# A change to a kernel

A Trainium2 kernel in raw Bass. Each change is traced through the code before it is run; then its result is given, and at the end why.

## The inputs

From the reference program:

~~~python
D_MODEL = 1024
BATCH = 1
SEQ = 256
DEPTH = 2
HEAD_DIM = 64
N_HEADS = 16
D_MIX = N_HEADS * HEAD_DIM
N_HEADS_A = 8
N_KV_A = 2
WINDOW = 128
N_HEADS_B = 4
MOBA_BLOCK = 256
MOBA_TOPK = 3
N_HEADS_C = 4
C_KV_LATENT = 128
N_IDX_HEADS = 4
IDX_DIM = 64
DSA_TOPK = 256
D_FF = 2816
N_BUCKETS = 32
MAX_DISTANCE = 128
RMS_EPS = 1e-6
Q_BLOCK = 128
A_Q = N_HEADS_A * HEAD_DIM
A_KV = N_KV_A * HEAD_DIM
B_QKV = N_HEADS_B * HEAD_DIM
C_Q = N_HEADS_C * HEAD_DIM
C_QIDX = N_IDX_HEADS * IDX_DIM
COL_SIZES = (A_Q, A_KV, A_KV, B_QKV, B_QKV, B_QKV, C_Q, C_KV_LATENT, C_QIDX, IDX_DIM, N_IDX_HEADS)
D_IN = A_Q + 2 * A_KV + 3 * B_QKV + C_Q + C_KV_LATENT + C_QIDX + IDX_DIM + N_IDX_HEADS
N_MIXERS = 2
N_CONV_LAYERS = (DEPTH + 1) // 2
N_ATTN_LAYERS = DEPTH // 2
CONV_WIDTH = 31
HEAD_DIM_2 = D_MODEL // N_HEADS
D_ATTN = N_HEADS * HEAD_DIM_2
BLOCK_Q = 128
LN_EPS = 1e-5
_first_inputs = second_inputs
_narrow_inputs = second_inputs
ATTN_WIDTH = N_HEADS * HEAD_DIM
def setup_inputs(seed=0):
    out = dict(first_inputs(seed))
    for name, value in second_inputs(seed + 1).items():
        if name != "x":
            out[name + "_2"] = value
    for name, value in third_inputs(seed + 2).items():
        if name != "x":
            out[name + "_3"] = value
    return out
def setup_inputs(seed=0):
    import zlib
    import numpy as np
    out = dict(_drawn_inputs(seed))
    spreads = {}
    factors = {'l0_attn_norm_3': 8.0,
     'l0_w_in_3': 3.757,
     'l0_cmp_pe_k_3': 8.0,
     'l0_cmp_w1_k_3': 8.0,
     'l0_cmp_w2_k_3': 8.0,
     'l0_cmp_pe_v_3': 64.0,
     'l0_cmp_w1_v_3': 8.0,
     'l0_cmp_w2_v_3': 7.749,
     'l0_w_out_3': 3.55,
     'l0_ffn_norm_3': 8.0,
     'l0_peer_wq_3': 8.0,
     'l0_peer_keys_3': 8.0,
     'l0_peer_u_3': 8.0,
     'l0_peer_v_3': 8.0,
     'l1_attn_norm_3': 8.0,
     'l1_w_in_3': 3.092,
     'l1_f_bias_3': 64.0,
     'l1_w_out_3': 3.064,
     'l1_ffn_norm_3': 22.883,
     'l1_peer_wq_3': 8.0,
     'l1_peer_keys_3': 8.0,
     'l1_peer_u_3': 8.0,
     'l1_peer_v_3': 8.0,
     'final_norm_3': 7.846}
    for name, (base, spread) in spreads.items():
        noise = np.random.default_rng([zlib.crc32(name.encode()), seed]).standard_normal(out[name].shape)
        drawn = base * np.exp(spread * noise) if base else spread * noise
        out[name] = __import__('jax').numpy.asarray(drawn.astype(out[name].dtype))
    for name, factor in factors.items():
        out[name] = (out[name] * factor).astype(out[name].dtype)
    return out
~~~

## The kernel

This version passes the check below. Parts that the changes do not touch are left out, as marked.

~~~python
import itertools
import math
from contextlib import ExitStack
import numpy as np
import concourse.bass as bass
from concourse import mybir
F32 = mybir.dt.float32
F32R = mybir.dt.float32r
U32 = mybir.dt.uint32
BF16 = mybir.dt.bfloat16
ALU = mybir.AluOpType
ACT = mybir.ActivationFunctionType
AX_X = mybir.AxisListType.X
P = 128
T = 256
TT = T // P
D = 1024
DC = D // P
HD = 64
NH = 16
# ... lines 21 to 24 left out
BANK = 512
# ... lines 26 to 33 left out
NKEYS = 128
PH = 8
TOPK = 16
NSEL = PH * TOPK
ROUNDS = NKEYS // 2
HALF = ROUNDS // 2
# ... lines 40 to 45 stand in the diff
    nf = np.maximum(n, 1).astype(np.float32)
    large = 16 + (np.log(nf / np.float32(16)) / np.float32(math.log(128 / 16)) * np.float32(16)).astype(np.int32)
    return np.where(n < 16, n, np.minimum(large, 31))
def constants():
# ... lines 50 to 63 left out
    half = np.float32(HD // 2)
# ... lines 65 to 71 left out
    c["iota"] = np.tile(np.arange(P)[None, :], (P, 1))
    u = np.arange(384)
    dist = 255 - u
    for name, valid in (("hotA", (dist >= 0) & (dist < 128)), ("hotB", dist >= 0)):
        hot = np.zeros((33, 384))
        hot[np.where(valid, t5_bucket(dist), 32), u] = 1.0
# ... lines 78 to 86 left out
CONST_AT = {}
# ... lines 88 to 108 left out
class Signal:
    def __init__(self, ctx, nc, name, step=1):
        self.sem = ctx.enter_context(nc.semaphore(name))
        self.step, self.count, self.start = step, 0, 0
    def up(self):
        self.count += self.step
        return self.sem
    def at(self, n):
        return self.start + n * self.step
    def later(self, n):
        self.count += n * self.step
class Views:
    pass
class Machine:
    def __init__(self, nc, dram, out, ctx, plan):
        self.nc, self.dram, self.out, self.plan = nc, dram, out, plan
        self.signals = []
        at = -(-nc.sbuf_base // 64) * 64
        end = nc.sbuf_usable_end // 64 * 64
        def sbuf(name, width, dt=F32, alias=None):
            nonlocal at
            place = at if alias is None else alias
            if alias is None:
                at += -(-4 * width // 64) * 64
            assert place + 4 * width <= end, (name, place, width)
            return nc.alloc_sbuf_tensor_at(name, [P, width], dt, offset=place)[:, :]
        def signal(name, step=1):
            self.signals.append(Signal(ctx, nc, name, step))
# ... lines 137 to 142 stand in the diff
        self.low = [sbuf(f"slab_low{i}", SLAB, F32R, place) for i, place in enumerate(places)]
        self.high = [sbuf(f"slab_high{i}", SLAB, F32R) for i in range(PARTS)]
        self.x = sbuf("x", DC * T).rearrange("p (c t) -> p c t", t=T)
        self.h = sbuf("h_parts", DC * 2 * T, F32R).rearrange("p (c a t) -> p c a t", a=2, t=T)
        self.consts = sbuf("consts", CONST_W)
        self.vectors = sbuf("vectors", VEC_W)
        self.room_words = (end - at) // 64 * 16
        room_end = at + 4 * self.room_words
        self.room = sbuf("room", self.room_words)
        self.hidden = sbuf("hidden_parts", HIDDEN_W, F32R, room_end - 4 * HIDDEN_W).rearrange("p (c a t) -> p c a t", a=2, t=T)
        self.taken = 0
# ... lines 154 to 163 left out
        self.up_scaled, self.gated, self.multiplied = signal("up_scaled"), signal("gated"), signal("multiplied")
# ... lines 165 to 194 left out
            signal(f"cmp_{n}") for n in ("scored", "shifted", "exped", "normed"))
        self.cmp_turned, self.cmp_settled, self.cmp_valued, self.cmp_collected = (
            signal(f"cmp_{n}") for n in ("turned", "settled", "valued", "collected"))
        self.gained, self.tabled, self.vc_scaled = signal("gained"), signal("tabled"), signal("vc_scaled")
# ... lines 199 to 205 stand in the diff
        self.taken = 0
        self.first_pair = {"ffn": 0, None: 0, "mixer_one": 2, "conv": 2}.get(before, 1)
        self.sum_pair = 1 if self.first_pair == 2 else 3
        self.sum_bank = self.banks[1 if before == "ffn" and stage != "ffn" else 2 * self.sum_pair + 1]
# ... lines 210 to 213 left out
    def const(self, name):
        at, width, rows = CONST_AT[name]
        return self.consts[0:rows, at:at + width]
    def vec(self, name, k=0, n=1):
        at = VEC_AT[name][0]
        return self.vectors[:, at + k:at + k + n]
    def carve(self, *dims, dt=None):
        width = math.prod(dims)
        view = self.room[:, self.taken:self.taken + width]
        self.taken += width
        assert self.taken <= self.room_words, self.taken
        view = view if dt is None else view.bitcast(dt)
        names = "abcd"[:len(dims)]
        if len(dims) == 1:
            return view
        return view.rearrange(f"p ({' '.join(names)}) -> p {' '.join(names)}", **dict(zip(names, dims)))
# ... lines 230 to 241 left out
    k.taken = k.room_words - HIDDEN_W - 16 - 2 * 384 - NH * T
    v = Views()
    v.table, v.line_a, v.line_b, v.raw_bias = k.carve(16), k.carve(384), k.carve(384), k.carve(NH, T)
    k.taken = 0
# ... lines 246 to 253 left out
    v.seconds, v.both, v.acts = k.carve(2, 2, T), k.carve(2, 2, T), k.carve(2, T)
# ... lines 255 to 259 left out
def mixer_one_views(k):
# ... lines 261 to 264 left out
    mark = k.taken
    v.square = k.carve(DC, T)
    k.taken = mark
# ... lines 268 to 299 left out
    for (name, _, kind), place in zip(MIXER_JOBS, places):
# ... lines 301 to 306 left out
def conv_views(k):
# ... lines 308 to 310 left out
    mark = k.taken
    v.square = k.carve(DC, T)
    k.taken = mark
    v.centred_square = k.carve(DC, T)
    v.squares, v.rstd = k.carve(2, T), k.carve(T)
    v.spread = k.carve(DC, 4, T + STEPS)
# ... lines 317 to 327 left out
    k.taken = 3 * DC * T
    v.h = k.carve(DC, T)
    norm_views(k, v)
    k.taken = 0
# ... lines 332 to 371 left out
def nsa_views(k):
# ... lines 373 to 379 left out
    v.gates, v.scales = k.carve(2, 48), k.carve(TT)
    v.raws, v.sines, v.cos, v.sin = k.carve(2, 2, T), k.carve(2, 2, T), k.carve(T), k.carve(T)
    mark = k.taken
    v.o = k.carve(DC, T)
    k.taken = mark
# ... lines 385 to 389 left out
    mark = k.taken
    v.blocks = k.carve(2, 2, 32, 32)
    k.taken = mark
# ... lines 393 to 407 left out
    for pair in range(NP):
        for i in range(TT):
            for branch, (kk, vv) in enumerate(((v.ks, v.vs), (v.kw, v.vw))):
                v.items.append(dict(
                    tile=i, pair=pair, q=v.q[:, pair, :], k=kk[:, pair // 4, :],
                    v=lambda e, kt, vv=vv, g=2 * (pair // 4): vv[:, kt, (g + e) * HD:(g + e + 1) * HD],
                    gate=v.gates[:, i, NH * (branch + 1) + 2 * pair:NH * (branch + 1) + 2 * pair + 2],
                    bias=k.const("causal")[:, P - i * P:T].unsqueeze(1).to_broadcast([P, 2, P * (i + 1)]), scale=v.scales[:, i:i + 1],
                    first=branch == 0, last=branch == 1, whole=TT * pair + i, diagonal=True))
# ... lines 417 to 419 left out
def peer_views(k):
    v = Views()
    v.hidden = k.carve(2 * HALF + 2 * EXTRA, T)
    end = k.taken
    k.taken = 0
    v.h = k.carve(DC, T)
    norm_views(k, v)
    k.taken = 2 * HALF * T
    v.keys, v.s, v.cand = k.carve(2 * PH, P), k.carve(PH, 4, P), k.carve(2, TT, 256)
    assert k.taken <= end
    k.taken = end
    v.slots = k.carve(3, T)
    mark = k.taken
# ... lines 433 to 440 stand in the diff
    v.part, v.ranks, v.small = k.carve(4, TOPK, dt=U32), k.carve(4, TOPK), k.carve(TT, 3, PH)
    v.tops = [v.chosen[:, i, 2, :].rearrange("p (h j) -> p h j", h=PH) for i in range(TT)]
    v.seq = peer_order()
    v.up_at = [v.seq.index(("up", r)) for r in range(ROUNDS)]
    v.down_at = [v.seq.index(("down", r)) for r in range(ROUNDS)]
    late = HALF + EXTRA
    v.place = [2 * r if r < late else 2 * (r - late) for r in range(ROUNDS)]
    windows = 2 * EXTRA - 4
    v.batches = [range(BATCHES * (s - 2) // windows, BATCHES * (s - 1) // windows) if 2 <= s < 2 + windows else range(0) for s in range(2 * EXTRA)]
    return v
def peer_order():
    late = HALF + EXTRA
    order = [("query", j) for j in range(PH)] + [("up", r) for r in range(late)]
    for r in range(ROUNDS):
        order += [("down", r)] + [("up", r + late)] * (r + late < ROUNDS)
# ... lines 456 to 460 left out
class TensorE:
# ... lines 462 to 491 left out
        bank = k.sum_bank
# ... lines 493 to 501 left out
    def project_slab(self, n, bank, by_token=0):
# ... lines 503 to 506 left out
        for half in range(2):
# ... lines 508 to 538 left out
    def ffn(self, v, first):
        k, nc = self.k, self.k.nc
        self.stage_enters(False)
        for f in range(FC):
# ... lines 543 to 554 left out
            if f == 0:
                firsts = [[part.rearrange("p (a k n) -> p a k n", a=2, k=DC) for part in self.take()] for _ in range(2)]
# ... lines 557 to 603 left out
    def mixer_one(self, v, l):
# ... lines 605 to 622 left out
        for tick in range(MIXER_TICKS):
# ... lines 624 to 649 left out
            if 9 <= tick < 13:
# ... lines 651 to 654 left out
                for m in (2 * (tick - 9), 2 * (tick - 9) + 1):
                    rows = slice(HD * (m % 4 % 2), HD * (m % 4 % 2) + HD)
# ... lines 657 to 659 left out
                    nc.tensor.matmul(k.banks[6 + m % 2][:, 0:keys], v.qi[rows, m % 4 // 2, m // 4 * P:(m // 4 + 1) * P],
                                     v.qi[rows, 2, 0:keys], start=True, stop=True).then_inc(k.dotted.up())
# ... lines 662 to 720 left out
        mm = nc.tensor.matmul(k.banks[7][:, 0:T], k.const("ones"), v.v[:, c, :], start=(c == 0), stop=(c == DC - 1), skip_group_check=True)
# ... lines 722 to 729 left out
    def stick(self, v):
# ... lines 731 to 735 left out
        for part in range(2):
            for n in range(NP):
                hd = part * NP + n
                rows = slice(HD * (hd % 2), HD * (hd % 2) + HD)
# ... lines 740 to 754 left out
            for pair in range(NP // 2):
# ... lines 756 to 760 left out
                for e in range(2):
                    n = 2 * pair + e
                    hd = part * NP + n
                    rows = slice(HD * e, HD * e + HD)
# ... lines 765 to 771 left out
    def project_half(self, n, half, bank, by_token=0):
# ... lines 773 to 820 left out
    def attend(self, v, tick, inputs, values):
        k, nc = self.k, self.k.nc
        for n in starting(v, tick - v.values_lag):
            it = v.items[n]
            i, first, last = it["tile"], it.get("first", True), it.get("last", True)
# ... lines 826 to 829 left out
            if "whole" in it and first:
# ... lines 831 to 837 left out
                first = False
# ... lines 839 to 861 left out
        for n in starting(v, tick):
# ... lines 863 to 867 left out
            for e in range(2):
                rows = slice(HD * e, HD * e + HD)
# ... lines 870 to 914 left out
    def project_quarter(self, n, part, bank, by_token, width=T):
# ... lines 916 to 945 left out
    def two_sums(self, v):
# ... lines 947 to 949 left out
        for c in range(DC):
            first, last = c == 0, c == DC - 1
# ... lines 952 to 954 left out
        for i in range(TT):
            for c in range(DC):
                first, last, tokens = c == 0, c == DC - 1, v.square[:, c, i * P:(i + 1) * P]
# ... lines 958 to 960 left out
    def compress_slab(self, v, m):
        k, nc = self.k, self.k.nc
        a, g, half = m // 4, m // 2 % 2, m % 2
        whole = self.take_whole()
        for n in range(16):
            at, cols = 32 * (n % 4), slice(n * P, (n + 1) * P)
            for gg in range(2):
                rows = slice(HD * gg, HD * gg + HD)
# ... lines 969 to 972 left out
    def nsa(self, v):
# ... lines 974 to 981 left out
        for tick in range(NSA_TICKS):
# ... lines 983 to 1032 left out
            if tick == 36:
                nc.tensor.wait_ge(k.compressed.sem, k.compressed.at(1))
                nc.tensor.wait_ge(k.roped.sem, k.roped.at(5))
                for i in range(TT):
                    for hd in range(NH):
                        rows = slice(HD * (hd % 2), HD * (hd % 2) + HD)
# ... lines 1039 to 1052 left out
    def peer(self, v):
# ... lines 1054 to 1063 left out
        for r in range(HALF):
            for e in range(2):
                self.expert_up(r, e)
        for s in range(2 * EXTRA):
            self.expert_up(HALF + s // 2, s % 2)
            if s == 1:
                self.turn_slots(v)
            for b in v.batches[s]:
                self.cross(v, b)
        for r in range(HALF - EXTRA):
            for e in range(2):
# ... lines 1075 to 1085 stand in the diff
        k, nc = self.k, self.k.nc
        for i in range(TT):
            nc.tensor.wait_ge(k.gate_ready.sem, k.gate_ready.at(i + 1))
            for a in range(3):
# ... lines 1090 to 1093 left out
        bank = k.banks[6 + hd % 2]
# ... lines 1095 to 1117 left out
    def expert_down(self, r, e):
        k, nc = self.k, self.k.nc
        if e == 0:
            self.pair = self.take()
            nc.tensor.wait_ge(k.hidden_ready.sem, k.hidden_ready.at(r + 1))
        high, low = self.pair
        at = FIRST_HIDDEN + 2 * (r % 2) + e
        for c in range(DC):
            cols = slice(e * D + c * P, e * D + (c + 1) * P)
            mm = self.product(k.banks[c // 2][:, (c % 2) * T:(c % 2 + 1) * T], (high[:, cols], low[:, cols]),
                              (k.hidden[:, at, 0, :], k.hidden[:, at, 1, :]),
                              r == 0 and e == 0 and c % 2 == 0, r == ROUNDS - 1 and e == 1, skip_group_check=True)
        if e == 1:
# ... lines 1131 to 1142 stand in the diff
        self.k, self.slab = k, 0
    def round_slab(self):
        k, nc = self.k, self.k.nc
        m = self.slab
# ... lines 1147 to 1155 left out
        nc.scalar.activation(k.high[m % PARTS][:, 0:width], k.slabs[m % RING][:, 0:width], ACT.Copy).then_inc(k.rounded.up())
# ... lines 1157 to 1176 left out
    def normed_input(self, v):
        k, nc = self.k, self.k.nc
        self.norm(v)
        for c in range(DC):
            nc.scalar.wait_ge(k.scaled.sem, k.scaled.at(c + 1))
            nc.scalar.activation(k.h[:, c, 0, :], v.h[:, c, :], ACT.Copy).then_inc(k.h_rounded.up())
    def out_project(self, v, collected, first):
        k, nc = self.k, self.k.nc
        for c in range(DC):
            nc.scalar.wait_ge(collected.sem, collected.at(first + c + 1))
            nc.scalar.activation(k.h[:, c, 0, :], v.o[:, c, :], ACT.Copy).then_inc(k.h_rounded.up())
        for j in range(DC // 2):
            self.round_slab()
    def evacuate(self, n, dst, bank):
        k, nc = self.k, self.k.nc
        nc.scalar.wait_ge(k.slab_done.sem, k.slab_done.at(n + 1))
        nc.scalar.activation(dst, bank, ACT.Copy).then_inc(k.evacuated.up())
    def projected(self, n, by_token):
        return self.k.banks[n % 3].rearrange("p (a t) -> p a t", a=2)[:, :, 0:by_token or T]
    def ffn(self, v, gain, first):
# ... lines 1197 to 1200 left out
        for c in range(DC):
            ready, value = k.x_ready(c // 2)
            nc.scalar.wait_ge(ready.sem, value)
            nc.scalar.activation(k.h[:, c, 0, :], k.x[:, c, :], ACT.Copy, scale=k.vec(gain, c)).then_inc(k.h_rounded.up())
        for j in range(DC // 2):
            nc.scalar.activation(v.square[:, 2 * j:2 * j + 2, :], k.x[:, 2 * j:2 * j + 2, :], ACT.Square).then_inc(k.squared.up())
        for tick in range(FC + 2):
# ... lines 1208 to 1211 left out
            if tick == 1 and first:
                nc.scalar.dma_start(k.bias_views.table[0:32, :], k.dram["bias_table"]).then_inc(k.small.up(), 16)
            if tick >= 2:
                f = tick - 2
                nc.scalar.wait_ge(k.multiplied.sem, k.multiplied.at(f + 1))
                nc.scalar.activation(k.hidden[:, f, 0, :], v.acts[:, f % 2, :], ACT.Copy).then_inc(k.hidden_rounded.up())
# ... lines 1218 to 1222 left out
            if tick < FC:
# ... lines 1224 to 1227 left out
                nc.scalar.activation(v.seconds[:, f % 2], k.bank_pairs[(f + k.first_pair) % 4][:, :, T:2 * T], ACT.Copy).then_inc(k.up_copied.up())
        for r in range(FC // 2):
            self.round_slab()
    def mixer_one(self, v, l):
        k, nc = self.k, self.k.nc
        self.stage_enters(True)
        nc.scalar.dma_start(v.w_idx, k.dram[f"w_idx{l}"]).then_inc(k.small.up(), 16)
        nc.scalar.dma_start(v.w_up, k.dram[f"w_kv_up{l}"]).then_inc(k.small.up(), 16)
        nc.scalar.dma_start(v.sinks, k.dram[f"sinks{l}"]).then_inc(k.small.up(), 16)
        self.early_input(v, k.vec(f"mix_norm{l}", 0, DC))
        for tick in range(MIXER_TICKS):
# ... lines 1239 to 1267 left out
            if tick == 14:
                nc.scalar.wait_ge(k.lat_made.sem, k.lat_made.at(1))
                nc.scalar.activation(v.keys[:, 4, :], k.banks[3][:, 0:T], ACT.Copy)
                nc.scalar.activation(v.vc, k.banks[3][:, T:T + 2 * HD].rearrange("p (i n) -> p i n", i=2), ACT.Copy).then_inc(k.lat_shared.up())
            self.attend(v, tick)
    def conv(self, v):
# ... lines 1274 to 1299 left out
        for c in range(DC):
# ... lines 1301 to 1303 left out
            nc.scalar.activation(v.mixed[:, c, 0, :], v.v[:, c, :], ACT.Copy).then_inc(k.mixed_rounded.up())
            if c in (3, 5, 7):
                self.round_slab()
    def store_lines(self, v, c):
# ... lines 1308 to 1311 left out
        nc.scalar.dma_start(k.dram["conv_lines"][c * P:(c + 1) * P, :], v.u[:, c, :]).then_inc(k.lines_stored[c % 2].up(), 16)
    def spread_lines(self, v, c):
        k, nc = self.k, self.k.nc
        nc.scalar.wait_ge(k.lines_stored[c % 2].sem, k.lines_stored[c % 2].at(c // 2 + 1))
        for a in range(4):
            nc.scalar.dma_start(v.spread[32 * a:32 * a + 32, c], k.dram["conv_spread"][c][a]).then_inc(k.lines_spread[c].up(), 16)
# ... lines 1318 to 1321 left out
    def stick(self, v):
# ... lines 1323 to 1326 left out
        for part in range(2):
# ... lines 1328 to 1339 left out
            for pair in range(NP // 2):
                at = part * NP // 2 + pair
                nc.scalar.wait_ge(k.valued.sem, k.valued.at(at + 1))
                nc.scalar.activation(v.o[:, at, :], k.banks[4 + pair % 2][:, 0:T], ACT.Copy).then_inc(k.collected_act.up())
            nc.scalar.wait_ge(k.collected_act.sem, k.collected_act.at((part + 1) * NP // 2))
        self.out_project(v, k.collected_act, 0)
    def early_input(self, v, gains):
# ... lines 1347 to 1349 left out
        for c in range(DC):
            ready, value = k.x_ready(c // 2)
            nc.scalar.wait_ge(ready.sem, value)
            nc.scalar.activation(k.h[:, c, 0, :], k.x[:, c, :], ACT.Copy, scale=gains[:, c:c + 1]).then_inc(k.h_rounded.up())
        for j in range(DC // 2):
            nc.scalar.activation(v.square[:, 2 * j:2 * j + 2, :], k.x[:, 2 * j:2 * j + 2, :], ACT.Square).then_inc(k.squared.up())
    def attend(self, v, tick):
        k, nc = self.k, self.k.nc
        for n in starting(v, tick - v.values_lag - 1):
# ... lines 1359 to 1362 left out
            nc.scalar.activation(v.o[:, it["pair"], it["tile"] * P:(it["tile"] + 1) * P], k.banks[7][:, 0:P],
                                 ACT.Copy).then_inc(k.collected_act.up())
            if it["tile"] == 1:
                nc.scalar.wait_ge(k.collected_act.sem, k.collected_act.at(it.get("whole", n) + 1))
                nc.scalar.activation(v.mixed[:, it["pair"], 0, :], v.o[:, it["pair"], :], ACT.Copy).then_inc(k.mixed_rounded.up())
        for n in starting(v, tick - v.turn_lag - 1):
# ... lines 1369 to 1372 left out
            nc.scalar.activation(v.probs_t[:, n % 3, :, 0:keys], k.banks[6].rearrange("p (e k) -> p e k", e=2)[:, :, 0:keys],
                                 ACT.Copy).then_inc(k.settled.up())
        for n in starting(v, tick - 1):
# ... lines 1376 to 1378 left out
            for e in range(2):
                row = v.probs[:, n % 5, e, 0:keys]
# ... lines 1381 to 1384 left out
    def fox(self, v):
        k, nc = self.k, self.k.nc
        self.stage_enters(False)
        nc.scalar.dma_start(v.w_f, k.dram["w_f"]).then_inc(k.small.up(), 16)
# ... lines 1389 to 1414 left out
    def nsa(self, v):
        k, nc = self.k, self.k.nc
        self.stage_enters(True)
        for dst, name in ((v.w_g, "w_gates"), (v.pe_k, "pe_k"), (v.pe_v, "pe_v"), (v.w2, "w2")):
            nc.scalar.dma_start(dst, k.dram[name]).then_inc(k.small.up(), 16)
        nc.scalar.wait_ge(k.gained.sem, k.gained.at(1))
        self.early_input(v, v.gains)
        for tick in range(NSA_TICKS):
# ... lines 1423 to 1469 left out
            if tick == 41:
                for i in range(TT):
                    nc.scalar.wait_ge(k.cmp_turned.sem, k.cmp_turned.at(i + 1))
                    nc.scalar.activation(v.turned_to[:, i], k.banks[6 + i], ACT.Copy).then_inc(k.cmp_settled.up())
            self.attend(v, tick)
    def peer(self, v, l):
# ... lines 1476 to 1484 left out
        for r in range(HALF):
            self.round_slab()
            self.activate(v, r)
        for r in range(HALF, HALF + EXTRA):
            self.round_slab()
            if r == HALF:
# ... lines 1491 to 1502 stand in the diff
                self.separate(v, r + 1)
            self.round_slab()
# ... lines 1505 to 1510 stand in the diff
        self.normed_input(v)
    def show_keys(self, v, hd):
        k, nc = self.k, self.k.nc
        nc.scalar.wait_ge(k.key_scored.sem, k.key_scored.at(hd + 1))
        nc.scalar.activation(v.s[:, hd], k.banks[6 + hd % 2].rearrange("p (r n) -> p r n", r=4), ACT.Copy).then_inc(k.key_shown.up())
    def activate(self, v, r):
        k, nc = self.k, self.k.nc
        nc.scalar.wait_ge(k.slab_done.sem, k.slab_done.at(v.up_at[r] + 1))
        if r >= HALF + EXTRA:
            nc.scalar.wait_ge(k.hidden_ready.sem, k.hidden_ready.at(r - HALF - EXTRA + 1))
        at = v.place[r]
        nc.scalar.activation(v.hidden[:, at:at + 2, :], k.banks[4 + r % 2].rearrange("p (e t) -> p e t", e=2), ACT.Gelu_apprx_tanh).then_inc(k.activated.up())
    def separate(self, v, r):
# ... lines 1524 to 1526 left out
        nc.scalar.wait_ge(k.multiplied.sem, k.multiplied.at(BATCHES * (r // HALF + 1)))
        at, place = FIRST_HIDDEN + 2 * (r % 2), v.place[r]
        nc.scalar.activation(k.hidden[:, at:at + 2, 0, :], v.hidden[:, place:place + 2, :], ACT.Copy).then_inc(k.hidden_rounded.up())
PIECES = 14
class VectorE:
# ... lines 1532 to 1551 left out
    def then(self, instruction):
        k = self.k
        instruction.then_inc(k.dve_step.up())
        k.nc.vector.wait_ge(k.dve_step.sem, k.dve_step.count)
# ... lines 1556 to 1584 left out
    def h_rest(self, c, src, first=0):
        k, nc = self.k, self.k.nc
        nc.vector.wait_ge(k.h_rounded.sem, k.h_rounded.at(first + c + 1))
# ... lines 1588 to 1615 left out
    def ffn(self, v, gain, first):
        k, nc = self.k, self.k.nc
        self.early_input(k.vec(gain, 0, DC))
        for tick in range(FC + 2):
# ... lines 1620 to 1625 left out
            if tick >= 2:
# ... lines 1627 to 1629 left out
                nc.vector.tensor_tensor(k.hidden[:, f, 1, :], act, k.hidden[:, f, 0, :], ALU.subtract).then_inc(k.hidden_ready.up())
            if 1 <= tick <= FC:
# ... lines 1632 to 1636 left out
                nc.vector.tensor_tensor(v.acts[:, f % 2, :], both[:, 1], both[:, 0], ALU.mult).then_inc(k.multiplied.up())
            if tick < FC:
# ... lines 1639 to 1641 left out
                if f >= 2:
                    nc.vector.wait_ge(k.multiplied.sem, k.multiplied.at(f - 1))
                nc.vector.tensor_tensor(both, k.bank_pairs[(f + k.first_pair) % 4][:, :, 0:T], v.seconds[:, f % 2], ALU.add).then_inc(k.up_added.up())
                nc.vector.wait_ge(k.up_added.sem, k.up_added.at(f + 1))
                nc.vector.tensor_tensor(both, both, v.rstd.unsqueeze(1).to_broadcast([P, 2, T]), ALU.mult).then_inc(k.up_scaled.up())
# ... lines 1647 to 1670 left out
    def mixer_one(self, v, l):
# ... lines 1672 to 1674 left out
        nc.vector.tensor_tensor(v.w_idx, v.w_idx, k.vec(f"mix_norm{l}", 0, DC).unsqueeze(2).to_broadcast([P, DC, 4]), ALU.mult).then_inc(k.gates_made.up())
        self.then(nc.vector.tensor_scalar(v.minus, v.sinks, -1.0, None, ALU.mult))
        for tick in range(MIXER_TICKS):
# ... lines 1678 to 1684 left out
            if tick % 4 == 0 and 1 <= n <= len(v.jobs) and v.jobs[n - 1][0] == "scaled":
                bank = k.banks[(n - 1) % 3].rearrange("p (a t) -> p a t", a=2)
                nc.vector.wait_ge(k.slab_done.sem, k.slab_done.at(n))
                nc.vector.tensor_tensor(v.jobs[n - 1][1], bank, v.rstd[:, 0:T].unsqueeze(1).to_broadcast([P, 2, T]), ALU.mult).then_inc(k.columns_scaled.up())
# ... lines 1689 to 1696 left out
            if 10 <= tick < 14:
                for m in (2 * (tick - 10), 2 * (tick - 10) + 1):
                    i, hd = m // 4, m % 4
                    keys = P * (i + 1)
                    row, cut = v.score[:, i, 0:keys], v.relus[:, m % 2, 0:keys]
# ... lines 1702 to 1723 left out
            if tick == 14:
                nc.vector.wait_ge(k.index_added.sem, k.index_added.at(8))
                for i in range(TT):
                    row = v.score[:, i, 0:P * (i + 1)]
                    hide = nc.vector.tensor_tensor(row, row, k.const("causal")[:, P - i * P:T], ALU.add)
                self.then(hide)
            if 14 <= tick < 22:
# ... lines 1731 to 1733 left out
                for i in range(TT):
                    row = v.score[:, i, 0:P * (i + 1)]
                    replace = nc.vector.match_replace(row, v.top[:, i, :], row, -3e38)
                self.then(replace)
            if tick == 22:
                for i in range(TT):
                    row = v.score[:, i, 0:P * (i + 1)]
# ... lines 1741 to 1745 left out
    def conv(self, v):
# ... lines 1747 to 1749 left out
        for c in range(DC):
# ... lines 1751 to 1755 left out
            nc.vector.tensor_tensor(v.raws[:, c % 2], bank, v.rstd.unsqueeze(1).to_broadcast([P, 2, T]), ALU.mult).then_inc(k.columns_scaled.up())
            nc.vector.tensor_tensor(v.weights[:, c], k.const("stack").unsqueeze(1).to_broadcast([P, 4 * STEPS, 32]),
                                    k.vec("w_dw", 32 * c, 32).unsqueeze(2).to_broadcast([P, 4 * STEPS, 32]), ALU.mult).then_inc(k.taps_made.up())
# ... lines 1759 to 1864 left out
    def normalise(self, v, tick):
        k, nc = self.k, self.k.nc
        for n in starting(v, tick - 1):
# ... lines 1868 to 1881 left out
            for e in range(2):
                row = v.probs[:, n % 5, e, 0:keys]
# ... lines 1884 to 1893 left out
    def fox(self, v):
# ... lines 1895 to 1897 left out
        nc.vector.tensor_tensor(v.w_f, v.w_f, k.vec("l1_attn_norm", 0, DC).unsqueeze(2).to_broadcast([P, DC, NH]), ALU.mult).then_inc(k.gates_made.up())
        for tick in range(2 * len(v.jobs) + DC + 1):
# ... lines 1900 to 1920 left out
            if half == 0 and 1 <= n <= len(v.jobs) and (n - 1) % 3 == 1:
                bank = k.banks[(n - 1) % 3].rearrange("p (a t) -> p a t", a=2)
                nc.vector.wait_ge(k.slab_done.sem, k.slab_done.at(n))
                nc.vector.tensor_tensor(v.jobs[n - 1][0], bank, v.rstd[:, 0:T].unsqueeze(1).to_broadcast([P, 2, T]), ALU.mult).then_inc(k.columns_scaled.up())
# ... lines 1925 to 1942 left out
    def nsa(self, v):
# ... lines 1944 to 1949 left out
        nc.vector.tensor_tensor(v.w_g, v.w_g, v.gains.unsqueeze(2).to_broadcast([P, DC, 48]), ALU.mult).then_inc(k.gates_made.up())
        for tick in range(NSA_TICKS):
# ... lines 1952 to 1973 left out
            if tick == 8:
                nc.vector.wait_ge(k.evacuated.sem, k.evacuated.at(2))
                nc.vector.tensor_tensor(v.vc, v.vc, v.rstd[:, 0:T].unsqueeze(1).to_broadcast([P, 2, T]), ALU.mult).then_inc(k.vc_scaled.up())
            if tick == 9:
                nc.vector.wait_ge(k.roped.sem, k.roped.at(1))
                nc.vector.wait_ge(k.vc_scaled.sem, k.vc_scaled.at(1))
                for a, (src, pos) in enumerate(((v.kc, v.pe_k), (v.vc, v.pe_v))):
                    for g in range(2):
                        for half in range(2):
# ... lines 1983 to 1985 left out
                            nc.vector.tensor_tensor(out, tok, pos[:, g, l0:l0 + 16].unsqueeze(2).to_broadcast([P, 16, NCMP]), ALU.add).then_inc(k.blocks_built.up())
            if tick == 11:
                nc.vector.wait_ge(k.gates_made.sem, k.gates_made.at(2))
                nc.vector.wait_ge(k.squared.sem, k.squared.at(DC // 2))
                for c in range(DC):
                    done = nc.vector.scalar_tensor_tensor(out=k.x[:, c, :], in0=k.x[:, c, :], scalar=k.vec("final_g2", c), in1=v.root[:, 0:T],
# ... lines 1992 to 2007 left out
    def compressed_shift(self, v, i):
# ... lines 2009 to 2019 left out
        nc.vector.tensor_tensor(sv, sv, v.cmp_stats[:, i, 0, :].unsqueeze(2).to_broadcast([P, NH, 16]), ALU.subtract).then_inc(k.cmp_shifted.up())
    def compressed_normalise(self, v, i):
# ... lines 2022 to 2030 left out
        nc.vector.tensor_tensor(sv, sv, stat[:, 2, :].unsqueeze(2).to_broadcast([P, NH, 16]), ALU.mult).then_inc(k.cmp_normed.up())
    def peer(self, v, l):
# ... lines 2033 to 2036 left out
        slabs, done = PH + HALF, 0
        for n in range(slabs):
            self.rest_slab()
            due = PIECES * PH * max(n - 1, 0) // (slabs - 3)
            for _ in itertools.islice(pieces, max(due - done, 0)):
                done += 1
        for _ in pieces:
            done += 1
        assert done == PIECES * PH, done
        self.weigh(v)
        nc.vector.wait_ge(k.slotted.sem, k.slotted.at(TT))
        self.one_hots(v, 0)
        self.one_hots(v, 1)
        for s in range(2 * EXTRA):
            if s % 2 == 0:
# ... lines 2052 to 2058 stand in the diff
            self.rest_slab()
            self.rest_slab()
        for s in range(2 * EXTRA):
            if s % 2 == 0:
                self.separate(v, HALF - EXTRA + s // 2 + 1)
# ... lines 2064 to 2071 stand in the diff
            self.rest_slab()
        self.add_down(len(v.seq))
    def top16(self, rows, values, where, n):
        nc = self.k.nc
        for half in range(2):
            cut = slice(8 * half, 8 * half + 8)
            for r in range(n):
                got = nc.vector.max(values(r, cut), rows(r))
            self.then(got)
            yield
            for r in range(n):
                placed = nc.vector.max_index(where(r, cut), values(r, cut), rows(r))
            if half == 0:
                yield
                for r in range(n):
                    placed = nc.vector.match_replace(rows(r), values(r, cut), rows(r), -3e38)
            self.then(placed)
            yield
    def choose(self, v, hd):
# ... lines 2091 to 2111 left out
        for r in range(4):
            row = v.hot[:, TOPK * r:TOPK * (r + 1), :]
            timed = nc.vector.tensor_tensor(row, row, v.index[:, b, r, :].unsqueeze(1).to_broadcast([P, TOPK, TOPK]), ALU.mult)
        self.then(timed)
        yield
        for i in range(TT):
            keyed = nc.vector.tensor_reduce(v.chosen[:, i, 0:2, TOPK * hd:TOPK * (hd + 1)],
                                            v.hot[:, 2 * TOPK * i:2 * TOPK * (i + 1), :].rearrange("p (a j) n -> p a j n", a=2), AX_X, ALU.add)
        self.then(keyed)
        yield
    def weigh(self, v):
        k, nc = self.k, self.k.nc
        for i in range(TT):
            first = nc.vector.tensor_copy(v.small[:, i, 2, :].unsqueeze(2), v.tops[i][:, :, 0:1])
        self.then(first)
        for i in range(TT):
            nc.vector.tensor_tensor(v.tops[i], v.tops[i], v.small[:, i, 2, :].unsqueeze(2).to_broadcast([P, PH, TOPK]), ALU.subtract).then_inc(k.gate_shifted.up())
        for i in range(TT):
            nc.vector.wait_ge(k.gate_powered.sem, k.gate_powered.at(i + 1))
            self.then(nc.vector.tensor_reduce(v.small[:, i, 0, :], v.tops[i], AX_X, ALU.add))
            self.then(nc.vector.reciprocal(v.small[:, i, 1, :], v.small[:, i, 0, :]))
# ... lines 2133 to 2162 stand in the diff
        at, place = FIRST_HIDDEN + 2 * (r % 2), v.place[r]
        nc.vector.wait_ge(k.hidden_rounded.sem, k.hidden_rounded.at(r + 1))
        nc.vector.tensor_tensor(k.hidden[:, at:at + 2, 1, :], v.hidden[:, place:place + 2, :], k.hidden[:, at:at + 2, 0, :],
                                ALU.subtract).then_inc(k.hidden_ready.up())
class GpSimd:
# ... lines 2168 to 2185 left out
    def ffn(self, v, first):
# ... lines 2187 to 2189 left out
        if first:
# ... lines 2191 to 2195 left out
            nc.gpsimd.dma_start(b.raw_bias, k.dram["bias_skew"]).then_inc(k.move.up(), 16)
            k.skewed_at = k.move.count
    def mixer_one(self, v, l):
        k, nc = self.k, self.k.nc
        self.stage_enters(True)
        if l == 1:
            nc.gpsimd.wait_ge(k.move.sem, k.move.start)
            nc.gpsimd.dma_start(v.bias, k.dram["bias_rows"]).then_inc(k.move.up(), 16)
        self.add_squares(v)
        if l == 0:
            nc.gpsimd.wait_ge(k.bias_copied.sem, k.bias_copied.at(NH // 2))
            nc.gpsimd.dma_start(k.dram["bias_rows"], v.bias).then_inc(k.move.up(), 16)
# ... lines 2208 to 2255 left out
class SyncE:
    def __init__(self, k):
        self.k = k
    def load_slabs(self):
        k, nc = self.k, self.k.nc
        for m, (name, j) in enumerate(k.plan):
            if m >= RING:
                nc.sync.wait_ge(k.slab_done.sem, m - RING + 1)
            nc.sync.dma_start(k.slabs[m % RING][:, 0:k.width(m)], k.dram[name][j]).then_inc(k.arrived[m % RING].up(), 16)
    def store(self):
        k, nc = self.k, self.k.nc
        nc.sync.wait_ge(k.x_done.sem, k.x_done.count)
        nc.sync.dma_start(k.out, k.x).then_inc(k.stored.up(), 16)
        nc.sync.wait_ge(k.stored.sem, k.stored.count)
def program(nc, dram, out, ctx, stages):
# ... lines 2271 to 2273 left out
    nc.scalar.dma_start(k.x, dram["x"]).then_inc(k.small.up(), 16)
    nc.scalar.dma_start(k.vectors, dram["vectors"]).then_inc(k.small.up(), 16)
    nc.gpsimd.dma_start(k.consts, dram["consts"]).then_inc(k.move.up(), 16)
# ... lines 2277 to 2280 left out
    before = None
    for stage, *args in stages:
        k.begin(stage, before)
        before = stage
        if stage == "ffn":
            v, first = ffn_views(k), len(args) == 4
# ... lines 2287 to 2374 left out
def layout(i):
# ... lines 2376 to 2378 left out
    for name, (at, width, rows) in CONST_AT.items():
# ... lines 2380 to 2413 left out
        up = i["w_kv_up_c"][l]
# ... lines 2415 to 2440 left out
    rows = (heads[:, None] * HD + np.arange(HD)).reshape(-1)
    order = np.concatenate([kv[0], kv[1], rows, kv[2], kv[4], kv[3], kv[5]])
    a["w_nsa"] = tiles(w[:, order])
    gates = w[:, D + 6 * 256:].reshape(D, 3, NH)[:, :, heads]
    a["w_gates"] = np.ascontiguousarray(gates.reshape(DC, P, 48).transpose(1, 0, 2))
    a["w_nsa_out"] = down_slabs(i["l0_w_out_3"][rows])
# ... lines 2447 to 2453 left out
def build(nc, arrays, stages):
    dram = {n: nc.dram_tensor(f"in_{n}", v.shape, F32, kind="ExternalInput").ap() for n, v in arrays.items()}
    out = nc.dram_tensor("out_x", [P, DC, T], F32, kind="ExternalOutput").ap()
    scratch = nc.dram_tensor("bias_lines", [NH, 384], F32)
    dram["bias_lines"] = scratch.ap()
    dram["bias_skew"] = bass.AP(scratch, 0, [[1, P], [384, NH], [1, T]])
# ... lines 2460 to 2465 stand in the diff
def kernel(**inputs):
    import concourse.bacc as bacc
    from concourse.bass_utils import run_bass_kernel_spmd
    arrays = layout({name: np.asarray(value) for name, value in inputs.items()})
# ... lines 2470 to 2474 left out
~~~

## The check

Each version is built for the chip and then run in the instruction-level simulator with its race detector on. The run must end, and the outputs must be finite and agree with the reference within bounds. A version can fail by a data race, a semaphore race, a deadlock, NaN or inf, wrong values, a read of memory that it has not written, or a refusal by the build. The simulator fills memory that was never written with NaN and refuses most reads of bytes that still belong to an earlier tile.

## Change 1, to the kernel above

~~~diff
--- before.py
+++ after.py
@@ -40,6 +40,8 @@
 EXTRA = 14
 BATCH = 8
 BATCHES = T // BATCH
+RETURNS = 6
+RETURN_LEAD = 4
 FIRST_HIDDEN = FC - 4
 def t5_bucket(dist):
     n = np.maximum(dist, 0)
@@ -137,6 +139,7 @@
             return self.signals[-1]
         psum = ctx.enter_context(nc.psum_tensor("psum", [P, 8 * BANK], F32))
         self.banks = [psum[:, i * BANK:(i + 1) * BANK] for i in range(8)]
+        self.wide_banks = [psum[:, 2 * i * BANK:2 * (i + 1) * BANK] for i in range(4)]
         self.bank_pairs = [psum[:, 2 * i * BANK:2 * (i + 1) * BANK].rearrange("p (e k) -> p e k", e=2) for i in range(4)]
         places = [at + 4 * SLAB * i for i in range(RING)]
         self.slabs = [sbuf(f"slab{i}", SLAB) for i in range(RING)]
@@ -199,7 +202,9 @@
         self.key_scored, self.key_shown, self.activated = signal("key_scored"), signal("key_shown"), signal("activated")
         self.gate_shifted, self.gate_powered, self.gate_ready = signal("gate_shifted"), signal("gate_powered"), signal("gate_ready")
         self.slots_turned, self.slotted = signal("slots_turned"), signal("slotted")
-        self.matched, self.hot, self.crossed = signal("matched"), signal("hot"), signal("crossed")
+        self.hot, self.crossed, self.staged = signal("hot"), signal("crossed"), signal("gates_staged")
+        self.gates_stored = [signal(f"gates_stored{i}", 16) for i in range(2)]
+        self.gates_back = [signal(f"gates_back{i}", 16) for i in range(RETURNS)]
     def begin(self, stage, before):
         for signal in self.signals:
             signal.start = signal.count
@@ -433,8 +438,15 @@
     v.hot = k.carve(4 * TOPK, TOPK)
     k.taken = mark
     v.firsts = k.carve(2, BATCH, P)
-    v.seconds = k.carve(2, BATCH, 2 * HALF)
+    v.seconds = [k.carve(BATCH, NKEYS)]
     assert k.taken <= k.room_words - 4 * 2 * T
+    k.taken = mark
+    v.returned = k.carve(RETURNS, BATCH, NKEYS // 2)
+    k.taken = k.room_words - 4 * 2 * T
+    v.seconds.append(k.carve(BATCH, NKEYS))
+    v.staged = k.carve(2, BATCH, NKEYS // 2)
+    assert k.taken <= k.room_words
+    v.crossings = [k.wide_banks[i].rearrange("p (t n) -> p t n", n=NKEYS) for i in (0, 1, 3)]
     k.taken = k.room_words - 4 * 2 * T
     v.chosen, v.q, v.at = k.carve(TT, 3, NSEL), k.carve(2, T), k.carve(2, TT, TOPK, dt=U32)
     v.best, v.found, v.index = k.carve(2, 4, TOPK), k.carve(2, 4, TOPK, dt=U32), k.carve(2, 4, TOPK)
@@ -1075,11 +1087,7 @@
                 self.expert_down(r, e)
             for e in range(2):
                 self.expert_up(HALF + EXTRA + r, e)
-        for s in range(2 * EXTRA):
-            self.expert_down(HALF - EXTRA + s // 2, s % 2)
-            for b in v.batches[s]:
-                self.cross(v, BATCHES + b)
-        for r in range(HALF, ROUNDS):
+        for r in range(HALF - EXTRA, ROUNDS):
             for e in range(2):
                 self.expert_down(r, e)
     def turn_slots(self, v):
@@ -1131,12 +1139,12 @@
             mm.then_inc(k.slab_done.up())
     def cross(self, v, b):
         k, nc = self.k, self.k.nc
-        bank = k.banks[6 + b % 2]
+        bank = v.crossings[b % 3]
         nc.tensor.wait_ge(k.hot.sem, k.hot.at(b + 1))
-        if b >= 2:
-            nc.tensor.wait_ge(k.multiplied.sem, k.multiplied.at(b - 1))
+        if b >= 3:
+            nc.tensor.wait_ge(k.staged.sem, k.staged.at(b - 2))
         for t in range(BATCH):
-            mm = nc.tensor.matmul(bank[:, 2 * HALF * t:2 * HALF * (t + 1)], v.firsts[:, b % 2, t, :], v.seconds[:, b % 2, t, :], start=True, stop=True)
+            mm = nc.tensor.matmul(bank[:, t, :], v.firsts[:, b % 2, t, :], v.seconds[b % 2][:, t, :], start=True, stop=True)
         mm.then_inc(k.crossed.up())
 class ScalarE:
     def __init__(self, k):
@@ -1491,12 +1499,19 @@
                 for i in range(TT):
                     nc.scalar.wait_ge(k.gate_shifted.sem, k.gate_shifted.at(i + 1))
                     nc.scalar.activation(v.tops[i], v.tops[i], ACT.Exp).then_inc(k.gate_powered.up())
+            for b in v.batches[2 * (r - HALF)]:
+                self.stage_gates(v, b)
             self.activate(v, r)
             if r == HALF:
                 for i in range(TT):
                     nc.scalar.wait_ge(k.slots_turned.sem, k.slots_turned.at(i + 1))
                     nc.scalar.activation(v.slots[:, 0:3, i * P:(i + 1) * P], k.banks[6 + i][:, 0:3 * P].rearrange("p (a t) -> p a t", a=3),
                                          ACT.Copy).then_inc(k.slotted.up())
+            for b in v.batches[2 * (r - HALF) + 1]:
+                self.stage_gates(v, b)
+        self.store_gates(v, BATCHES - 1)
+        for i in range(2):
+            nc.scalar.wait_ge(k.gates_stored[i].sem, k.gates_stored[i].at(BATCHES // 2))
         self.separate(v, 0)
         for r in range(ROUNDS):
             if r + 1 < ROUNDS:
@@ -1505,6 +1520,31 @@
             if r + HALF + EXTRA < ROUNDS:
                 self.round_slab()
                 self.activate(v, r + HALF + EXTRA)
+            if r < RETURN_LEAD:
+                self.return_gates(v, r)
+            for s in range(2 * (r - HALF + EXTRA), 2 * (r - HALF + EXTRA) + 2):
+                for b in v.batches[s] if 0 <= s < 2 * EXTRA else ():
+                    if b + RETURN_LEAD < BATCHES:
+                        self.return_gates(v, b + RETURN_LEAD)
+    def stage_gates(self, v, b):
+        k, nc = self.k, self.k.nc
+        nc.scalar.wait_ge(k.multiplied.sem, k.multiplied.at(b + 1))
+        if b >= 2:
+            nc.scalar.wait_ge(k.gates_stored[b % 2].sem, k.gates_stored[b % 2].at(b // 2))
+        nc.scalar.activation(v.staged[:, b % 2], v.crossings[b % 3][:, :, NKEYS // 2:NKEYS], ACT.Copy).then_inc(k.staged.up())
+        if b >= 1:
+            self.store_gates(v, b - 1)
+    def store_gates(self, v, b):
+        k, nc = self.k, self.k.nc
+        nc.scalar.wait_ge(k.staged.sem, k.staged.at(b + 1))
+        nc.scalar.dma_start(k.dram["gates"][b], v.staged[:, b % 2].rearrange("p t n -> p (t n)")).then_inc(k.gates_stored[b % 2].up(), 16)
+    def return_gates(self, v, b):
+        k, nc = self.k, self.k.nc
+        if b == 0:
+            nc.scalar.wait_ge(k.crossed.sem, k.crossed.at(BATCHES))
+        if b >= RETURNS:
+            nc.scalar.wait_ge(k.multiplied.sem, k.multiplied.at(BATCHES + b - RETURNS + 1))
+        nc.scalar.dma_start(v.returned[:, b % RETURNS].rearrange("p t n -> p (t n)"), k.dram["gates"][b]).then_inc(k.gates_back[b % RETURNS].up(), 16)
     def normed_input_with_keys(self, v, l):
         k, nc = self.k, self.k.nc
         nc.scalar.dma_start(v.keys.rearrange("p c n -> p (c n)"), k.dram[f"keys{l}"]).then_inc(k.small.up(), 16)
@@ -2052,7 +2092,8 @@
                 self.rest_slab()
             for b in v.batches[s]:
                 self.multiply(v, b)
-                self.one_hots(v, b + 2)
+                if b + 2 < BATCHES:
+                    self.one_hots(v, b + 2)
         self.separate(v, 0)
         for r in range(HALF - EXTRA):
             self.separate(v, r + 1)
@@ -2064,8 +2105,6 @@
                 self.rest_slab()
             for b in v.batches[s]:
                 self.multiply(v, BATCHES + b)
-                if BATCHES + b + 2 < 2 * BATCHES:
-                    self.one_hots(v, BATCHES + b + 2)
         for r in range(HALF, ROUNDS):
             if r + 1 < ROUNDS:
                 self.separate(v, r + 1)
@@ -2133,30 +2172,33 @@
             nc.vector.tensor_tensor(v.tops[i], v.tops[i], v.small[:, i, 1, :].unsqueeze(2).to_broadcast([P, PH, TOPK]), ALU.mult).then_inc(k.gate_ready.up())
     def one_hots(self, v, b):
         k, nc = self.k, self.k.nc
-        half, t0 = b // BATCHES, b % BATCHES * BATCH
+        t0 = b * BATCH
         iota = k.const("iota")
-        def spread(row, n):
-            return v.slots[:, row, t0:t0 + BATCH].unsqueeze(2).to_broadcast([P, BATCH, n])
         if b >= 2:
             nc.vector.wait_ge(k.crossed.sem, k.crossed.at(b - 1))
-        match = v.seconds[:, b % 2]
-        nc.vector.tensor_tensor(match, spread(1, 2 * HALF), iota[:, 2 * HALF * half:2 * HALF * (half + 1)].unsqueeze(1).to_broadcast([P, BATCH, 2 * HALF]),
-                                ALU.is_equal).then_inc(k.matched.up())
-        nc.vector.tensor_tensor(v.firsts[:, b % 2], spread(0, P), iota.unsqueeze(1).to_broadcast([P, BATCH, P]), ALU.is_equal)
-        nc.vector.wait_ge(k.matched.sem, k.matched.at(b + 1))
-        hot = nc.vector.tensor_tensor(match, match, spread(2, 2 * HALF), ALU.mult)
+        nc.vector.tensor_tensor(v.firsts[:, b % 2], v.slots[:, 0, t0:t0 + BATCH].unsqueeze(2).to_broadcast([P, BATCH, P]),
+                                iota.unsqueeze(1).to_broadcast([P, BATCH, P]), ALU.is_equal)
+        for t in range(BATCH):
+            hot = nc.vector.tensor_scalar(v.seconds[b % 2][:, t, :], iota, v.slots[:, 1, t0 + t:t0 + t + 1], v.slots[:, 2, t0 + t:t0 + t + 1],
+                                          ALU.is_equal, ALU.mult)
         hot.then_inc(k.hot.up())
     def multiply(self, v, b):
         k, nc = self.k, self.k.nc
-        half, t0 = b // BATCHES, b % BATCHES * BATCH
-        gates = k.banks[6 + b % 2].rearrange("p (t n) -> p n t", t=BATCH)
-        if b % BATCHES == 0:
+        half, n = b // BATCHES, b % BATCHES
+        t0 = n * BATCH
+        if n == 0:
             nc.vector.wait_ge(k.activated.sem, k.activated.at(HALF * (half + 1)))
-        nc.vector.wait_ge(k.crossed.sem, k.crossed.at(b + 1))
-        runs = ((0, 0, 2 * HALF),) if half == 0 else ((0, 2 * HALF, 2 * EXTRA), (2 * EXTRA, 0, 2 * HALF - 2 * EXTRA))
-        for first, place, n in runs:
-            rows = v.hidden[:, place:place + n, t0:t0 + BATCH]
-            done = nc.vector.tensor_tensor(rows, gates[:, first:first + n, :], rows, ALU.mult)
+        if half == 0:
+            nc.vector.wait_ge(k.crossed.sem, k.crossed.at(n + 1))
+            rows = v.hidden[:, 0:2 * HALF, t0:t0 + BATCH]
+            gates = v.crossings[n % 3][:, :, 0:NKEYS // 2].rearrange("p t n -> p n t")
+            nc.vector.tensor_tensor(rows, gates, rows, ALU.mult).then_inc(k.multiplied.up())
+            return
+        nc.vector.wait_ge(k.gates_back[n % RETURNS].sem, k.gates_back[n % RETURNS].at(n // RETURNS + 1))
+        gates = v.returned[:, n % RETURNS].rearrange("p t n -> p n t")
+        for first, place, count in ((0, 2 * HALF, 2 * EXTRA), (2 * EXTRA, 0, 2 * HALF - 2 * EXTRA)):
+            rows = v.hidden[:, place:place + count, t0:t0 + BATCH]
+            done = nc.vector.tensor_tensor(rows, gates[:, first:first + count, :], rows, ALU.mult)
         done.then_inc(k.multiplied.up())
     def separate(self, v, r):
         k, nc = self.k, self.k.nc
@@ -2460,6 +2502,7 @@
     lines = nc.dram_tensor("conv_lines", [DC * P, LINE], F32)
     dram["conv_lines"] = lines.ap()
     dram["conv_spread"] = [[bass.AP(lines, c * P * LINE + STEPS * a, [[LINE, 32], [32 * LINE, 4], [1, T + STEPS]]) for a in range(4)] for c in range(DC)]
+    dram["gates"] = nc.dram_tensor("peer_gates", [BATCHES, P, BATCH * NKEYS // 2], F32).ap()
     dram["bias_rows"] = nc.dram_tensor("bias_rows", [P, NH, T], F32).ap()
     with ExitStack() as ctx:
         program(nc, dram, out, ctx, stages)
~~~

### Trace

1. Hunks in order.
   - Constants: RETURNS = 6, RETURN_LEAD = 4.
   - `wide_banks`: two-bank PSUM views.
   - Signals: `matched` goes; `staged`, two `gates_stored` and six `gates_back` come.
   - `peer_views`: `seconds` becomes a list of two places; `returned`, `staged` and `crossings` are new.
   - TensorE `peer`: the second-half `cross` loop is removed and the downs are merged.
   - TensorE `cross`: three bank pairs, with a wait on `staged`.
   - ScalarE `peer`: adds `stage_gates`, `store_gates`, `return_gates` and waits on `gates_stored`.
   - VectorE `peer`: `one_hots` only below BATCHES.
   - `one_hots` and `multiply` are rewritten.
   - `build`: DRAM tensor `peer_gates`.

2. Shapes. BATCHES = 256/8 = 32. A wide bank is 1024 fp32, viewed as 8 x 128. Matmul t writes columns 128t to 128t+127: t = 0..3 in the lower bank, 4..7 in the upper, so none crosses a bank. Pairs 0, 1, 3 are banks 0-3 and 6-7. Ups use `k.banks[4 + r % 2]`, which is disjoint. Each cross matmul has start and stop set, so no sum is left open.

3. SBUF places. `firsts` is 2048 words and `seconds[0]` 1024, total 3072, the same as before. `returned` is 6*8*64 = 3072 at the same mark, so the existing assert bounds it. The tail is 4*2*T = 2048 words: `seconds[1]` 1024 plus `staged` 1024 fill it exactly. That tail is also `k.hidden` slots FIRST_HIDDEN to FC-1, and it holds `chosen`, `q`, `at`, `small` and the rest. The lifetimes need a check.

4. Does `one_hots(1)` overwrite `chosen` (768 words) or `q` too early? `turn_slots` reads `chosen` after `gate_ready`; ScalarE then raises `slotted`; VectorE does `wait_ge(k.slotted.sem, k.slotted.at(TT))` before `one_hots(0)`. `q` feeds the key scores, consumed by `choose` before `weigh`. `stage_gates` overwrites the rest only after `multiplied.at(1)`, which VectorE raises after its last use of `small`. Closed.

5. Does `separate(0)` write `k.hidden` over live `staged` or `seconds[1]`? Before it, ScalarE runs `store_gates(v, BATCHES - 1)` and waits for each `gates_stored[i].at(BATCHES // 2)`: 16 stores per parity, all landed. `separate` waits for `multiplied.at(32)`, which follows `crossed.at(32)`, so `seconds[1]` is dead. Closed.

6. Batch schedule: windows = 24. s=2 gives {0}, s=3 {1}, s=4 {2,3}, s=5 {4}, s=6 {5}, s=7 {6,7}; s=25 gives {30,31}. At most two per s, so batch b-3 always belongs to an earlier s than b.

7. Deadlock in the first phase? TensorE at s=4 does up(34,0), cross 2, then cross 3, which needs `staged.at(1)`. ScalarE stages batch 0 at r=33 before `activate(33)`, needing multiply 0 and cross 0 at s=2: available. Cross 7 at s=7 needs `staged.at(5)`, batch 4, staged after `activate(34)`, which needs up(34,1), issued at s=5 before cross 4. For even s the stage precedes `activate(r)` and needs only up(r,0). VectorE's slab part for r needs ScalarE's `round_slab`, first in the iteration. The last trip, cross 31, needs batch 28, from s=23. No cycle.

8. PSUM ordering. Pair b%3 is written by cross b, read by multiply b (`crossed.at(n + 1)`), then by ScalarE after `multiplied.at(b + 1)`, then rewritten by cross b+3 after `staged.at(b + 1)`. VectorE and ScalarE thus never read one batch's pair together; the Trainium skill's PSUM page makes even read-against-read on one bank and quadrant a collision, so that wait matters. Banks 6-7: the `turned` slots were read before `slotted`, upstream of every `hot`. Banks 0-2 were query banks, evacuated before scoring and therefore before `hot`; bank 3 took no query. The first down needs `hidden_ready.at(1)`, after `separate(0)`, after all staging. Closed.

9. `one_hots`: slot b%2 is reused after `crossed.at(b - 1)`, which is batch b-2. The eight `tensor_scalar` calls compute (iota == slot 1) * slot 2 with two fp32 [P,1] scalars, into disjoint rows. None reads another's output, so dropping `matched` drops no dependency. `hot` sits on the last; VectorE is strict FIFO per the Trainium skill, so the `firsts` write is also earlier. The values equal the old ones. The largest b is 31, and cross asks at most `hot.at(32)`.

10. Store path. Store b is issued after `staged.at(b + 1)`. Stage b reuses slot b%2 after `gates_stored[b % 2].at(b // 2)`: b=2 waits for one store (batch 0, issued in stage 1); b=31 waits for 15, batches 1 to 29. At most one store per semaphore is in flight, so increments of 16 cannot mix.

11. Return path. `returned` overlays `firsts` and `seconds[0]`; return 0 waits for `crossed.at(32)`, so their readers are done. The DRAM stores were all waited for on ScalarE, the issuing engine, before the first load. Return b >= 6 waits for `multiplied.at(32 + b - 5)`, batch b-6 of the second half, the previous user of the slot. VectorE waits for `gates_back[n % 6].at(n // 6 + 1)`: n=0 one, n=6 two, n=31 six in slot 1 (1,7,13,19,25,31). Batch n+6 returns only after multiply n consumed n, so one load per semaphore is in flight.

12. Second-phase deadlock? ScalarE returns 0..3 at r=0..3. At r=18+s//2 it returns b+4, waiting for multiply b-2. That batch was returned when b-6 was handled or in the lead. VectorE, to reach it, needs `separate(r + 1)` and the slab of that iteration, both done by ScalarE at the top of that iteration. All 32 returns are out by r=30. `separate(32)`, at r=31, needs `multiplied.at(64)`; the last multiplies sit at s=25, before VectorE's own `separate(32)` at s=26. VectorE's `activated.at(64)` is met after r=17. No cycle.

13. Indices. Staged columns 64..127 are gates for seconds 64..127. Half 1 uses gates 0:28 on hidden places 64..91 (r=32..45) and 28:64 on places 0..35 (r=46..63), as `v.place` says. Half 0 uses columns 0:64. `hidden[:, ...]` lines are complete: 28 + 36 = 64.

14. Merged downs: r from 18 to 63, each once, after the 18 mixed rounds; slab order is unchanged and each down waits on `hidden_ready`. The second peer call starts from the new `start` values; its stores to `gates` follow VectorE's consumed loads through `multiplied`. DRAM rows are [128, 512], matching 8*64.

15. Semaphores grow by eight net; the full total lies partly in left-out lines. The new operands are legal: ScalarE and VectorE read PSUM, and DMAs touch only SBUF and DRAM.

16. Forecast: no fault found on any schedule. The riskiest access is `staged` and `seconds[1]` sharing the `k.hidden` tail; the `gates_stored[i].at(BATCHES // 2)` waits before `separate(v, 0)` close it, with the `multiplied` wait. The residual risk is in the omitted lines, such as the semaphore total. A pass is expected.

Verdict before the run: it passes the check (chance of passing: 87 in 100).

### Result

The version passed the check. It also gave the right result on a Trainium2 chip.

## Why change 1 passed

A near version failed with a data race:

~~~text
PsumBankConflict: PSUM bank conflict (core 0): Activation READ(psum) and the earlier DVE READ(psum) both use PSUM bank 0, partitions 0-31, and nothing orders them: the earlier instruction is DVE instruction #2358 and engine Activation is only synchronized with DVE instructions through #2346.
Prior Instruction I-33263 : DVE TensorTensor wait:S[crossed]>=1 out=[dt.float32@room_64_set:[[29680, 128], [1, 8], [256, 64]]] in=[dt.float32@psum_set:[[4096, 128], [128, 8], [1, 64]], dt.float32@room_64_set:[[29680, 128], [1, 8], [256, 64]]] op=AluOpType.mult  update:S[multiplied]++1
[cut]
~~~

From that version to this one (the hunks that bear on the fault; 3 others are left out):

~~~diff
--- before.py
+++ after.py
@@ -1142,8 +1143,7 @@
         nc.tensor.wait_ge(k.hot.sem, k.hot.at(b + 1))
         if b >= 3:
-            nc.tensor.wait_ge(k.multiplied.sem, k.multiplied.at(b - 2))
             nc.tensor.wait_ge(k.staged.sem, k.staged.at(b - 2))
         for t in range(BATCH):
-            mm = nc.tensor.matmul(bank[:, t // 4, t % 4, :], v.firsts[:, b % 2, t, :], v.seconds[b % 2][:, t, :], start=True, stop=True)
+            mm = nc.tensor.matmul(bank[:, t, :], v.firsts[:, b % 2, t, :], v.seconds[b % 2][:, t, :], start=True, stop=True)
         mm.then_inc(k.crossed.up())
 class ScalarE:
@@ -1529,9 +1529,8 @@
     def stage_gates(self, v, b):
         k, nc = self.k, self.k.nc
-        nc.scalar.wait_ge(k.crossed.sem, k.crossed.at(b + 1))
+        nc.scalar.wait_ge(k.multiplied.sem, k.multiplied.at(b + 1))
         if b >= 2:
             nc.scalar.wait_ge(k.gates_stored[b % 2].sem, k.gates_stored[b % 2].at(b // 2))
-        nc.scalar.activation(v.staged[:, b % 2].rearrange("p (e t) n -> p e t n", e=2), v.crossings[b % 3][:, :, :, NKEYS // 2:NKEYS],
-                             ACT.Copy).then_inc(k.staged.up())
+        nc.scalar.activation(v.staged[:, b % 2], v.crossings[b % 3][:, :, NKEYS // 2:NKEYS], ACT.Copy).then_inc(k.staged.up())
         if b >= 1:
             self.store_gates(v, b - 1)
~~~

The likeliest break is two engines reading one PSUM pair. For batch b, VectorE's `multiply` reads columns 0 to 63 of each token in `v.crossings[n % 3]`, and ScalarE's `stage_gates` reads columns 64 to 127 of the same pair. The columns are disjoint but the banks are the same. The deciding rule is in the message, and the Trainium skill's PSUM page agrees: two engines on one bank and quadrant conflict, reads against reads included.

The protecting line is `nc.scalar.wait_ge(k.multiplied.sem, k.multiplied.at(b + 1))`. The near version had `k.crossed.at(b + 1)` there, the same event that released VectorE. Its message shows this: DVE I-33263, a `mult` waiting on `S[crossed]>=1`, and an Activation read of bank 0 that nothing orders after it. The Activation instruction is cut; it is likely the copy in `stage_gates`.

The new wait also makes `staged` imply `multiplied`. `cross` can therefore drop its `multiplied` wait and reuse the pair on `staged.at(b - 2)` alone. The other changed lines index `bank`, `v.crossings` and `v.staged` with one dimension fewer; the order of the two reads does not depend on them.

The trace in hindsight. The forecast was right. Step 8 decided it: it ordered `cross`, `multiply`, `stage_gates` and the next `cross` on a pair, and said that reads collide with reads. Step 16 ranked the SBUF tail as riskier, while the near run failed on step 8's pair.



Step 8's claim that banks 0-2 were "evacuated before scoring" and step 15's semaphore total rested on left-out lines; the pass shows only that neither makes the version fail. Step 9 infers from VectorE's FIFO order that the `firsts` write is done before `hot`. The version ran correctly on the chip, which supports the outcome without proving that order.

To carry over. When a change gives a second engine a read of a PSUM bank that another engine already reads, check that one waits for the other's completion rather than both for the producer, even if their columns are disjoint.
